# A change to a kernel

A Trainium2 kernel in raw Bass. Each change is traced through the code before it is run; then its result is given, and at the end why.

## The inputs

From the reference program:

~~~python
D_MODEL = 1024
BATCH = 1
SEQ = 256
DEPTH = 1
DEC_BATCH = 1
DEC_SEQ = 64
PAST_LEN = 256
CHUNK = 64
QBLOCK = 128
RMS_EPS = 1e-6
SSM_GROUPS = 32
SSM_GROUP_CH = 16
SSM_WIDTH = SSM_GROUPS * SSM_GROUP_CH
SSM_STATE = 64
DT_MIN = 0.001
DT_MAX = 0.1
MLA_HEADS = 8
QK_NOPE = 64
QK_ROPE = 32
QK_HEAD = QK_NOPE + QK_ROPE
V_HEAD = 64
Q_LORA = 384
KV_LORA = 256
ROPE_BASE = 10000.0
MLA_WIDTH = MLA_HEADS * V_HEAD
MEM_TOKENS = 256
MEM_HEADS = 4
MEM_HEAD = 128
MEM_WIDTH = MEM_HEADS * MEM_HEAD
N_BRANCHES = 3
IN_WIDTH = SSM_WIDTH + Q_LORA + KV_LORA + QK_ROPE + MEM_WIDTH + N_BRANCHES * D_MODEL
N_EXPERT_GROUPS = 4
EXPERTS_PER_GROUP = 8
N_EXPERTS = N_EXPERT_GROUPS * EXPERTS_PER_GROUP
TOP_K_IN_GROUP = 2
EXPERT_FF = 256
kernel_name = "hybrid_s5_mla_memxattn_hiermoe_stream_step"
~~~

The reference program's inputs, by name, type and shape:

~~~text
x_prompt: float32 [1, 256, 1024]
x_sample: float32 [1, 64, 1024]
cache_mla_ckv: float32 [1, 1, 256, 256]
cache_mla_kpe: float32 [1, 1, 256, 32]
cache_ssm_re: float32 [1, 1, 32, 64]
cache_ssm_im: float32 [1, 1, 32, 64]
cache_mem_k: float32 [1, 1, 256, 4, 128]
cache_mem_v: float32 [1, 1, 256, 4, 128]
mem_prompt: float32 [1, 256, 1024]
g_attn: float32 [1, 1024]
w_in: float32 [1, 1024, 4768]
ssm_a_re: float32 [1, 32, 64]
ssm_a_im: float32 [1, 32, 64]
ssm_log_dt: float32 [1, 32]
ssm_b_re: float32 [1, 32, 64, 16]
ssm_b_im: float32 [1, 32, 64, 16]
ssm_c_re: float32 [1, 32, 16, 64]
ssm_c_im: float32 [1, 32, 16, 64]
ssm_d: float32 [1, 512]
w_glu: float32 [1, 512, 2048]
g_qlat: float32 [1, 384]
w_uq: float32 [1, 384, 768]
g_kvlat: float32 [1, 256]
w_ukv: float32 [1, 256, 1024]
g_qn: float32 [1, 96]
g_kn: float32 [1, 96]
w_o_mla: float32 [1, 512, 1024]
g_mem: float32 [1, 1024]
w_mem_kv: float32 [1, 1024, 1024]
g_mqn: float32 [1, 128]
g_mkn: float32 [1, 128]
w_o_mem: float32 [1, 512, 1024]
w_out: float32 [1, 1024, 1024]
g_ffn: float32 [1, 1024]
w_rg: float32 [1, 1024, 4]
b_rg: float32 [1, 4]
w_re: float32 [1, 1024, 32]
b_re: float32 [1, 4, 8]
w_e1: float32 [1, 32, 1024, 256]
w_e3: float32 [1, 32, 1024, 256]
w_e2: float32 [1, 32, 256, 1024]
~~~

## The kernel

This version passes the check below. Parts that the changes do not touch are left out, as marked.

~~~python
import math
from contextlib import ExitStack
import numpy as np
import concourse.bass as bass
from concourse import mybir
F32 = mybir.dt.float32
I32 = mybir.dt.int32
ALU = mybir.AluOpType
ACT = mybir.ActivationFunctionType
AX = mybir.AxisListType
D = 1024
KD = D // 128
# ... lines 13 to 26 left out
NG, EPG = 4, 8
NE, FF = NG * EPG, 256
B = 32
PAIRS, TEAM = NE // 2, 128 // B
TEAMS = NE // TEAM
NJ = (TOK - 1) // B
NOV = (2 * TOK - NE) // B
NBLK = NE + NOV
OV_TEAMS = -(-NOV // TEAM)
FAR = 65536.0
UPS, DOWNS = 7, 6
# ... lines 38 to 50 left out
CONST, NCONST = layout([("ident", 128), ("upper", 128), ("ones", 128), ("iota", 128), ("blocks", NJ),
                        ("teams", TEAMS)])
EARLY, NEARLY = layout([("rope", 3 * 2 * ROPE), ("mask0", 128), ("mask1", 256), ("sel_b", 2), ("sel_c", 4)])
def constants():
# ... lines 55 to 77 left out
    put("teams", np.tile(128 * np.arange(TEAMS), (128, 1)))
# ... lines 79 to 84 left out
def over_d(name, kt, per_tile, slots):
    CHUNKS.extend((f"{name}{g}", kt, per_tile * nd) for g, (d0, nd) in enumerate(groups_of(name)))
    SLOT_OF.extend(slots)
# ... lines 88 to 207 left out
    for n in range(len(KQ_UNITS) + KQ_LAG):
        if n < len(KQ_UNITS):
            put("kq", n)
        if n in (4, 7, 10, 13, 15, 17, 18, 19):
            fill()
        if 0 <= n - NORM_LAG < len(KQ_UNITS):
            put("norm_kq", n - NORM_LAG)
        if n >= KQ_LAG:
            put("kqT", n - KQ_LAG)
    fill(KD)
    fills = [("gateB", d) for d in range(KD)] + [("gateA", d) for d in range(KD)]
    whole = attention("mla", MLA_UNITS, 1)
    fill(1)
    for t in whole:
        put("mla", "OT", t)
    while turn < GP:
        fill(1)
        out.extend(later)
        later.clear()
        start_turn()
    out.extend(later)
    later.clear()
    put("last_y")
    gelu_of(3)
    fill(1)
    put("finals")
    fill(KD)
    for d in range(KD):
        put("outB", d)
    out.extend(later)
    return out
# ... lines 239 to 245 stand in the diff
    return ADDS * (n // len(SUMS)) + sum(len(cs) for _, cs in SUMS[:n % len(SUMS) + 1])
MIDDLE = middle()
NOT_UNITS = ("turn_in", "turn_scan", "turn_back", "norm_qm", "norm_mk", "norm_kq", "norm_ql", "norm_ck",
             "z0", "z1", "z2", "z3", "last_y", "finals")
def emptier(unit):
    if unit[0] in ("mem", "mla"):
        return {"S": "act", "PT": "act", "O": "dve", "OT": "act"}[unit[1]]
    return "dve" if unit[0].startswith("out") else "act"
def units_in_order():
    out = [(("xT", t, g), ("dve", "act")[g]) for t in range(NT) for g in range(2)]
    out += [(("u", 0), "act"), ("par", "act")] + [(("u", m), "act") for m in range(1, 4)]
    out += [(("memT", t, g), "act") for t in range(2) for g in range(2)]
    out += [(step, emptier(step)) for step in MIDDLE if step[0] not in NOT_UNITS]
    for d in range(KD):
        out += [(("glug", d), "act"), (("gluv", d), "dve")]
    for step in TAIL:
        out += [(step + (g,), "act") for g in range(2)] if step[0] == "yT" else [(step, "dve")]
    return out
UNITS = units_in_order()
UNIT_NO = {k: n for n, (k, _) in enumerate(UNITS)}
def last_use():
    out = {f"u{n}": ("u", 2 * n + 1) for n in range(2)}
    out |= {c: (c, NT - 1) for c in ("ql", "kv", "qm0", "qm1")}
    out |= {c: (c, 1) for c in ("mk0", "mk1", "mv0", "mv1")}
    out |= {"ukv": ("kq", 9), "uq": ("kq", len(KQ_UNITS) - 1)}
    for g, (d0, nd) in enumerate(DGROUPS):
        for br in "CB":
            out |= {f"gate{br}{g}": (f"gate{br}", d0 + nd - 1)}
        out |= {f"glu{g}": ("gluv", d0 + nd - 1), f"gateA{g}": ("gateA", d0 + nd - 1), f"wout{g}": ("wout", g, NT - 1)}
    for g, (d0, nd) in enumerate(OGROUPS):
        out |= {f"out{br}{g}": (f"out{br}", d0 + nd - 1) for br in "CB"}
# ... lines 277 to 292 left out
class Steps:
    def __init__(self, eng, own):
        self.eng, self.own, self.count = eng, own, {}
    def mark(self, ins, sem=None, by=1):
        sem = self.own if sem is None else sem
# ... lines 298 to 303 left out
def build(nc, a, o, scratch):
    ctx = ExitStack()
    with ctx:
# ... lines 307 to 324 left out
        (ovcmp,), ov_end = place(at2 + size(hid.shape) + size(hidT.shape) + size(WG.shape), ("ovcmp", [1, NOV, NE]))
# ... lines 326 to 336 left out
        (Ek, ncmp, jcmp, cnt, tp), _ = place(
            at5, ("Ek", [128, 3, NT, NE]), ("ncmp", [128, NE, NJ]), ("jcmp", [128, 2, NT, NJ]), ("cnt", [128, 4, NE]),
            ("tp", [128, 2, NT, NE]))
# ... lines 340 to 342 left out
        (wr, brow, lg, r8, i8, ex4, prod, gf), at7 = place(
            at6, ("wr", [128, KD, NG + NE]), ("brow", [128, NG + NE]), ("lg", [128, NT, 40]), ("r8", [128, 4, NT, 8]),
# ... lines 345 to 352 left out
        (rs, ridg, ovf, ovi), routes_end = place(at_routes, ("rs", [128, 24, NT]), ("ridg", [128, 2, NT, TEAMS]), ("ovf", [1, 2, OV_TEAMS * TEAM]),
                                                 ("ovi", [1, OV_TEAMS * TEAM + 1], I32))
# ... lines 355 to 370 left out
        (gsmall,), _ = place(at12 + size(hT.shape) + size(oTmem.shape), ("gsmall", [128, QL + KVL + 2 * QK + 2 * MD]))
        late = max(at13, at8 + 4 * 16384 + 5 * 8192)
        (uT, gelu, mtmp, mergedT, *W), at14 = place(late, ("uT", [128, 4, TOK]), ("gelu", [128, 2, TOK]), ("mtmp", [128, 2, TOK]),
                                                    ("mergedT", [128, KD, TOK]), *[(f"W{i}", [128, WSLOT]) for i in range(WSLOTS)])
        gsig = gelu
        (s5raw, dtraw), _ = place(late + 10240, ("s5raw", [GP, 5, 128]), ("dtraw", [GP, 2]))
        E13, E2 = [None] * UPS, [None] * DOWNS
        at = at8
        for kind, n in (("up", 0), ("up", 1), ("down", 0), ("down", 1), ("up", 2), ("up", 3), ("down", 2), ("down", 3), ("down", 4)):
            if kind == "up":
                (E13[n],), at = place(at, (f"E13_{n}", [128, 2, KD, FF]))
            else:
                (E2[n],), at = place(at, (f"E2_{n}", [128, 2, D]))
        (E2[5], E13[4], E13[5], E13[6]), at15 = place(late, ("E2_5", [128, 2, D]), *[(f"E13_{n}", [128, 2, KD, FF]) for n in (4, 5, 6)])
        PS = ctx.enter_context(nc.psum_tensor("PS", [128, 8, 512], F32))
        BU, YB, FIRST_ROWS = 5, 7, 5
        LAST_RANKS = len(UNITS) % RING
        def const(name, rows_=128):
            x, y = CONST[name] if name in CONST else EARLY[name]
            return (cst if name in CONST else early)[0:rows_, x:y]
        ident = const("ident")
        rope = const("rope").rearrange("p (n c d) -> p n c d", n=3, c=2)
        g_ql = gsmall[:, 0:QL]
        g_kv = gsmall[:, QL:QL + KVL]
        o1 = QL + KVL
        g_qn, g_kn = gsmall[:, o1:o1 + QK], gsmall[:, o1 + QK:o1 + 2 * QK]
        g_mq, g_mk = gsmall[:, o1 + 2 * QK:o1 + 2 * QK + MD], gsmall[:, o1 + 2 * QK + MD:]
        names = """x0_loaded x1_loaded x2_loaded x_again gx_loaded params_loaded ident_loaded const_loaded early_loaded warm_ready gains_loaded mem_loaded s5_loaded cache_loaded
            gffn_loaded router_loaded psum_full emptied_act emptied_dve sums_ready rstd_ready h_ready mem_ready
            s5_raw_ready s5_scaled s5_mag_ready s5_reduced s5_sin_ready s5_den s5_rden s5_padded s5_angles s5_trig turn_tables
            bu_full bu_free h_state y_full y_skipped y_square y_inner y_tanh z_ready finals_copied finals_full
            finals_out ql_ready ck_ready qm_ready mk_ready scores_max kq_ready gcol_ready gcol_loaded merged h2_ready
            router_ready logits_in logits_exp onehot_ready rank_full chosen ov_ready gated rows_full rows_ready weights_full weights_ready xt_full xt_ready
            ab_full tanh_ready hid_ready ht_full ht_ready y_mm y_dve y_act sum_full sum_added
            ov_w ov_chosen ov_gated ov_rows_full ov_rows_ready ov_weights_full ov_weights_ready ov_xt_full ov_xt_ready ov_ab ov_tanh ov_hid ov_ht_full ov_ht_ready ov_y_mm ov_y_dve ov_sum_full
            ov_added ov_step ov_done stored pe_passed act_step dve_step pool_step dve_moe ov_half""".split()
        s = {n: sem(n) for n in names}
        chunk_loaded = [sem(f"chunk_loaded{i}") for i in range(WSLOTS)]
        up_loaded = [sem(f"up_loaded{i}") for i in range(UPS)]
        down_loaded = [sem(f"down_loaded{i}") for i in range(DOWNS)]
        def bank(key):
            return PS[:, UNIT_NO[key] % RING, :]
        def emptied_at(n):
            who = UNITS[n][1]
            return s["emptied_" + who], sum(1 for _, w in UNITS[:n + 1] if w == who)
        def chunk(name, kt, cols):
            return W[SLOT_OF[CHUNK_NO[name]]][:, 0:kt * cols].rearrange("p (k n) -> p k n", k=kt)
        def chunk_view(name):
            _, kt, cols = CHUNKS[CHUNK_NO[name]]
            return chunk(name, kt, cols)
        def chunk_source(name):
            w_in = a["w_in"][0].rearrange("(p k) n -> p k n", k=KD)
            w_mem = a["w_mem_kv"][0].rearrange("(p k) n -> p k n", k=KD)
            dst = chunk_view(name)
            cols = CHUNKS[CHUNK_NO[name]][2]
            first = {"u0": C_U, "u1": C_U + 256, "ql": C_QL, "kv": C_KV, "qm0": C_QM, "qm1": C_QM + 256}
            if name in first:
                return [(dst, w_in[:, :, first[name]:first[name] + cols])]
            if name[:2] in ("mk", "mv"):
                c = (512 if name[1] == "v" else 0) + 256 * int(name[2])
                return [(dst, w_mem[:, :, c:c + cols])]
            if name == "ukv":
                return [(dst, a["w_ukv"][0].rearrange("(k p) n -> p k n", p=128))]
            if name == "uq":
                return [(dst, a["w_uq"][0].rearrange("(k p) n -> p k n", p=128))]
            d0, nd = groups_of(name)[int(name[-1])]
            if name.startswith("gate"):
                c = C_GATE + D * {"A": BRANCH_A, "B": BRANCH_B, "C": BRANCH_C}[name[4]] + 128 * d0
                return [(dst, w_in[:, :, c:c + cols])]
            if name.startswith("out"):
                w = a["w_o_mem"] if name[3] == "C" else a["w_o_mla"]
# ... lines 442 to 453 left out
        e13_src = [a["w_e1"][0].rearrange("e (p k) n -> p e k n", k=KD), a["w_e3"][0].rearrange("e (p k) n -> p e k n", k=KD)]
        e2_src = a["w_e2"][0].rearrange("e (j p) n -> p e j n", p=128)
# ... lines 456 to 458 left out
        def _(sp):
            st = Steps(sp, None)
            stored = []
            def store(dst, src):
                stored.append(st.mark(sp.dma_start(dst, src), s["stored"], 16))
            def load_chunk(n):
                if FORMER[n] is not None:
# ... lines 466 to 499 left out
                sp.dma_start(gcol[0:NOPE, n:n + 1], a[name][0][0:NOPE].rearrange("(p o) -> p o", o=1),
                             allow_slow_non_contiguous=True).then_inc(s["gcol_loaded"], 16)
            load_chunk(3)
            load_chunk(4)
            for n in range(2):
                r = slice(128 * n, 128 * n + 128)
                sp.dma_start(ckv[:, 2 + n, 0:KVL], a["cache_mla_ckv"][0][0][r, :]).then_inc(s["cache_loaded"], 16)
                sp.dma_start(ckv[:, 2 + n, KVL:], a["cache_mla_kpe"][0][0][r, :]).then_inc(s["cache_loaded"], 16)
                sp.dma_start(mk[:, 1, n, :], a["cache_mem_k"][0][0][r].rearrange("t h d -> t (h d)")).then_inc(s["cache_loaded"], 16)
                sp.dma_start(mv[:, 1, n, :], a["cache_mem_v"][0][0][r].rearrange("t h d -> t (h d)")).then_inc(s["cache_loaded"], 16)
            for n in range(5, CHUNK_NO["kv"] + 1):
                load_chunk(n)
            for t in range(2):
                sp.wait_ge(s["mk_ready"], t + 1)
                sp.wait_ge(*emptied_at(UNIT_NO["mv1", t]))
                store(o["mem_k"][128 * t:128 * t + 128, :], mk[:, 0, t, :])
                store(o["mem_v"][128 * t:128 * t + 128, :], mv[:, 0, t, :])
            for n in range(CHUNK_NO["gateC0"], CHUNK_NO["uq"] + 1):
                load_chunk(n)
            for t, (f, n) in enumerate(TILES):
                sp.wait_ge(s["ck_ready"], t + 1)
                j = KEY_OF_TILE[t]
                store(o["ckv_p"][f:f + n, :] if t < 2 else o["ckv_s"], ckv[0:n, j, 0:KVL])
                store(o["kpe_p"][f:f + n, :] if t < 2 else o["kpe_s"], ckv[0:n, j, KVL:])
            for n in range(CHUNK_NO["outC0"], CHUNK_NO["glu0"]):
                load_chunk(n)
            sp.wait_ge(s["psum_full"], UNIT_NO["mla", "S", len(MLA_UNITS) - 1] + 1)
            for t, (f, n) in enumerate(TILES):
                sp.dma_start(X[0:n, t, :], xp[f:f + n, :] if t < 2 else xs).then_inc(s["x_again"], 16)
            sp.wait_ge(s["h_state"], GP)
            sp.dma_start(grow[:], a["g_ffn"][0].partition_broadcast(128)).then_inc(s["gffn_loaded"], 16)
            sp.wait_ge(s["finals_out"], 1)
# ... lines 532 to 541 stand in the diff
            sp.wait_ge(s["y_skipped"], 4)
            sp.dma_start(wr[:, :, 0:NG], a["w_rg"][0].rearrange("(p k) n -> p k n", k=KD)).then_inc(s["router_loaded"], 16)
            sp.dma_start(wr[:, :, NG:], a["w_re"][0].rearrange("(p k) n -> p k n", k=KD)).then_inc(s["router_loaded"], 16)
            sp.dma_start(gf[:], a["g_ffn"][0].rearrange("(p k) -> p k", k=KD)).then_inc(s["router_loaded"], 16)
            sp.dma_start(brow[:, 0:NG], a["b_rg"][0].partition_broadcast(128)).then_inc(s["router_loaded"], 16)
            sp.dma_start(brow[:, NG:], a["b_re"][0].rearrange("g e -> (g e)").partition_broadcast(128)).then_inc(s["router_loaded"], 16)
            done(("mla", "OT", NT - 1))
            load_up(0)
            load_down(0)
            load_chunk(CHUNK_NO["glu1"])
            load_up(1)
            load_down(1)
            load_chunk(CHUNK_NO["glu2"])
            st.after(stored[-1])
            load_up(2)
            load_up(3)
            load_chunk(CHUNK_NO["wout0"])
            done(("outB", KD - 1))
            load_down(2)
            load_chunk(CHUNK_NO["wout1"])
            load_chunk(CHUNK_NO["wout2"])
            load_down(3)
            load_down(4)
            sp.wait_ge(s["merged"], KD)
            load_down(5)
            done(LAST_WOUT[NT - 1])
            for e in range(4, UPS):
                load_up(e)
            for p in range(PAIRS):
                if 2 * p + UPS < NE:
                    sp.wait_ge(s["ab_full"], p + 1)
                    for e in range(2 * p, min(2 * p + 2, NE - UPS)):
                        load_up(e + UPS)
                if 2 * p + DOWNS < NE:
                    sp.wait_ge(s["y_mm"], p + 1)
                    for e in range(2 * p, min(2 * p + 2, NE - DOWNS)):
# ... lines 578 to 586 stand in the diff
                        for n in range(2):
# ... lines 588 to 597 stand in the diff
            st.after(stored[-1])
        @block.tensor
        def _(pe):
            mm = nc.tensor.matmul
            def begin(key):
                n = UNIT_NO[key]
                if n >= RING:
                    pe.wait_ge(*emptied_at(n - RING))
                return bank(key)
            def end(ins):
                ins.then_inc(s["psum_full"], 1)
            def use(name):
                sem_, value = chunk_loaded_at(name)
                pe.wait_ge(sem_, value)
                return chunk_view(name)
            def emptied(key):
                pe.wait_ge(*emptied_at(UNIT_NO[key]))
            pe.wait_ge(s["warm_ready"], 2)
            for n in range(8):
                mm(PS[:, YB, 0:256], wB[:, 0, 0, :], wB[:, 0, 1:3, :], start=True, stop=True)
            pe.wait_ge(s["ident_loaded"], 16)
            for t, (f, n) in enumerate(TILES):
                for g in range(2):
                    pe.wait_ge(s["h_ready"], 2 * t + g + 1)
                    out = begin(("xT", t, g))
                    for k in range(4):
                        ins = nc.tensor.transpose(out[:, k * n:k * n + n], Hn[0:n, t, 4 * g + k::KD], ident[0:n, 0:n])
                    end(ins)
            def feature_major(key, w, cols, rhs, kt):
                out = begin(key)
                for k in range(kt):
                    ins = mm(out[:, 0:TOK], w[:, k, cols:cols + 128], rhs[:, k, :], start=(k == 0), stop=(k == kt - 1))
# ... lines 630 to 639 left out
            def parameters():
                pe.wait_ge(s["s5_raw_ready"], 1)
                out = begin("par")
# ... lines 643 to 707 left out
            def attention(kind, units, step, m):
# ... lines 709 to 724 left out
                    if step == "S":
                        for x in range(nh):
                            for c in range(parts):
# ... lines 728 to 730 left out
                                else:
                                    k0 = 0 if t < 2 else 256
                                    lhs, rhs = qT[0:QK, h, f:f + n], kT[0:QK, h, k0:k0 + nk]
# ... lines 734 to 838 left out
            def route(t):
# ... lines 840 to 844 left out
                for k in range(KD):
                    ins = mm(out[0:n, 0:NG + NE], yT[:, k, 0:n], wr[:, k, :], start=(k == 0), stop=(k == KD - 1))
                end(ins)
            both = Ek[:, 2]
            def first_ranks():
                pe.wait_ge(s["onehot_ready"], 1)
                pe.wait_ge(s["const_loaded"], 16)
                mm(PS[:, YB, 0:2 * NE], const("upper"), both[:, 0:2, :].rearrange("p t e -> p (t e)"), start=True, stop=False)
                mm(PS[:, YB, NE:2 * NE], const("ones"), both[:, 0, :], start=False, stop=True).then_inc(s["rank_full"], 1)
                for t in range(NT - 1):
                    mm(PS[:, LAST_RANKS, 0:2 * NE], const("ones"), both[:, t:t + 1, :].broadcast_to([128, 2, NE]), start=(t == 0), stop=False)
            def last_ranks():
                pe.wait_ge(s["onehot_ready"], 2)
                mm(PS[:, LAST_RANKS, 0:NE], const("upper", DEC), both[0:DEC, 2, :], start=False, stop=False)
                mm(PS[:, LAST_RANKS, NE:2 * NE], const("ones", DEC), both[0:DEC, 2, :], start=False, stop=True).then_inc(s["rank_full"], 1)
# ... lines 860 to 884 left out
                        first_ranks()
                    rows_turned(*which)
                else:
                    route(*which)
            choose_first((0, 1))
            last_ranks()
            choose_first((2,))
            pe.wait_ge(s["emptied_dve"], sum(1 for _, w in UNITS if w == "dve"))
            pe.wait_ge(s["emptied_act"], sum(1 for _, w in UNITS if w == "act"))
            def row_transposes(full):
                for k in range(KD):
                    ins = nc.tensor.transpose(PS[:, k // 4, 128 * (k % 4):128 * (k % 4) + 128], xg[:, k::KD], ident)
                    if k % 4 == 3:
                        ins.then_inc(full, 1)
            def x_transposes(g):
                pe.wait_ge(s["rows_ready"], 2 * g + 2)
                row_transposes(s["xt_full"])
            def weight_transposes(full):
                for t, (f, n) in enumerate(TILES):
                    ins = nc.tensor.transpose(PS[:, 7, f:f + n], Sg[0:n, t, :], ident[0:n, 0:n])
                ins.then_inc(full, 1)
            def spread(g):
                pe.wait_ge(s["gated"], g + 1)
                if g > 0:
                    pe.wait_ge(s["sum_added"], added_by(len(SUMS) * (g - 1) + 3))
                weight_transposes(s["weights_full"])
            def up(p):
                for e in (2 * p, 2 * p + 1):
                    pe.wait_ge(up_loaded[e % UPS], 32 * (e // UPS + 1))
                pe.wait_ge(s["xt_ready"], 2 * (p // 2) + 1)
                if p >= 2:
                    pe.wait_ge(s["hid_ready"], p - 1)
# ... lines 917 to 922 stand in the diff
                for n, slot in enumerate(slots):
                    for j in range(2):
                        r = 64 * n + B * j
                        ins = mm(PS[r:r + B, 2 + par, 0:FF], xT[:, k, place_ + B * n:place_ + B * n + B],
                                 E13[slot][:, :, k, 128 * j:128 * j + 128], start=(k == 0), stop=(k == KD - 1))
                return ins
            def hid_transpose(p):
                par = p % 2
                pe.wait_ge(s["hid_ready"], p + 1)
                if p > 0:
                    pe.wait_ge(s["ht_ready"], p)
                nc.tensor.transpose(PS[:, 4, 0:128], hid[:, par, :], ident).then_inc(s["ht_full"], 1)
            def down(p):
                for e in (2 * p, 2 * p + 1):
                    pe.wait_ge(down_loaded[e % DOWNS], 16 * (e // DOWNS + 1))
                pe.wait_ge(s["ht_ready"], p + 1)
# ... lines 939 to 947 stand in the diff
                            ins = mm(PS[r:r + B, 5, :], hidT[:, par, 64 * n + B * j:64 * n + B * j + B],
                                     E2[slot][:, j, 512 * c:512 * c + 512], start=(j == 0), stop=(j == 1))
                return ins
            def sum_products(n):
                t, cs = SUMS[n % len(SUMS)]
                f, rows_ = TILES[t]
                for c in cs:
                    r = 64 * c if len(cs) > 1 else 0
                    ins = mm(PS[r:r + rows_, 6 + n % len(SUMS) % 2, :], WG[:, f:f + rows_], yb[:, c, :], start=True, stop=True)
                return ins
            def add_team(g, ns):
                for n in ns:
                    m = len(SUMS) * g + n
                    if n == 0:
                        pe.wait_ge(s["weights_ready"], g + 1)
                        pe.wait_ge(s["y_dve"], 2 * g + 2)
                        pe.wait_ge(s["y_act"], 2 * g + 2)
                        if g > 0:
                            pe.wait_ge(s["sum_added"], ADDS * g)
                    if n >= 2:
                        pe.wait_ge(s["sum_added"], added_by(m - 2))
# ... lines 969 to 974 stand in the diff
                elif p % 2 == 1 and p < PAIRS - 1:
                    choose(p // 2 + 1)
                hid_transpose(p)
                if p > 0 and p % 2 == 0:
                    add_team(p // 2 - 1, range(3, len(SUMS)))
                elif p % 2 == 1 and p < PAIRS - 1:
                    x_transposes(p // 2 + 1)
                if p % 2 == 0:
# ... lines 983 to 993 stand in the diff
                    pe.wait_ge(s["ov_rows_ready"], 2 * i + 2)
                    row_transposes(s["ov_xt_full"])
                    pe.wait_ge(s["ov_gated"], i + 1)
                    weight_transposes(s["ov_weights_full"])
                    pe.wait_ge(s["ov_xt_ready"], 2 * i + 2)
                    pe.wait_ge(s["ov_w"], 16 * 3 * TEAM * i + 16 * 3 * TEAM)
                    for h in range(2):
                        for k in range(KD):
                            ins = up_products(k, [2 * h, 2 * h + 1], 64 * h, h)
                        ins.then_inc(s["ov_ab"], 1)
                        pe.wait_ge(s["ov_hid"], 2 * i + h + 1)
                        nc.tensor.transpose(PS[:, 4, 0:128], hid[:, h, :], ident).then_inc(s["ov_ht_full"], 1)
                        pe.wait_ge(s["ov_ht_ready"], 2 * i + h + 1)
                        if h > 0:
                            pe.wait_ge(s["ov_y_dve"], 2 * i + h)
                        down_products([2 * h, 2 * h + 1], h).then_inc(s["ov_y_mm"], 1)
                    pe.wait_ge(s["ov_weights_ready"], i + 1)
                    pe.wait_ge(s["ov_y_dve"], 2 * i + 2)
                    for n in range(len(SUMS)):
                        if n >= 2:
                            pe.wait_ge(s["ov_added"], ADDS * i + added_by(n - 2))
                        sum_products(n).then_inc(s["ov_sum_full"], 1)
        @block.scalar
        def _(act):
            st = Steps(act, s["act_step"])
            fn = nc.scalar.activation
            junk_at = [None] * 4
            def full(key):
                act.wait_ge(s["psum_full"], UNIT_NO[key] + 1)
                return bank(key)
            def empty(dst, src, func=ACT.Copy, **kw):
# ... lines 1025 to 1060 left out
            for m in range(4):
                empty(uT[:, m, :], full(("u", m))[:, 0:TOK])
                if m == 0:
                    empty(s5par[:].rearrange("p n q -> p (n q)"), full("par")[:, 0:5 * GP])
# ... lines 1065 to 1126 left out
            def query_latents(t):
                f, n = TILES[t]
                if t == 0:
                    act.wait_ge(s["stored"], 16 * 10)
# ... lines 1131 to 1174 left out
            for kind, *which in MIDDLE:
# ... lines 1176 to 1179 left out
                elif kind.startswith("gate"):
                    if (kind, which[0]) == ("gateA", 0):
                        act.wait_ge(s["stored"], 16 * 10)
# ... lines 1183 to 1206 left out
            xT_flat = xT[:].rearrange("p k n -> p (k n)")
            def row_copies(g):
                copies(g, s["rows_full"], xg, s["rows_ready"], *([(s["xt_full"], 2 * g)] if g > 0 else []),
                       banks=0 if g > 0 else FIRST_ROWS)
            def x_copies(g):
                copies(g, s["xt_full"], xT_flat, s["xt_ready"], *([(s["ab_full"], 2 * g)] if g > 0 else []))
            def weight_copy(g):
                act.wait_ge(s["weights_full"], g + 1)
                if g > 0:
                    act.wait_ge(s["sum_full"], len(SUMS) * g)
                fn(WG[:], PS[:, 7, 0:TOK], ACT.Copy).then_inc(s["weights_ready"], 1)
            def gate(p):
                par = p % 2
                act.wait_ge(s["ab_full"], p + 1)
                if p >= 2:
                    act.wait_ge(s["ht_full"], p - 1)
                fn(hid[:, par, :], PS[:, 2 + par, 0:128], ACT.Tanh, scale=0.5).then_inc(s["tanh_ready"], 1)
            def y_copy(p):
                act.wait_ge(s["y_mm"], p + 1)
                if p >= 2 and p % 2 == 0:
                    act.wait_ge(s["sum_full"], len(SUMS) * (p // 2))
                fn(yb[64 * (p % 2):64 * (p % 2) + 64, 1, :], PS[64:128, 5, :], ACT.Copy).then_inc(s["y_act"], 1)
            row_copies(0)
            x_copies(0)
            for p in range(PAIRS):
                gate(p)
                if p % 2 == 0:
                    weight_copy(p // 2)
                elif p < PAIRS - 1:
                    row_copies(p // 2 + 1)
                    x_copies(p // 2 + 1)
# ... lines 1238 to 1245 stand in the diff
                    act.wait_ge(s["ov_xt_full"], 2 * i + 2)
                    for h in range(2):
                        fn(xT_flat[:, 512 * h:512 * h + 512], PS[:, h, :], ACT.Copy).then_inc(s["ov_xt_ready"], 1)
                    act.wait_ge(s["ov_weights_full"], i + 1)
                    fn(WG[:], PS[:, 7, 0:TOK], ACT.Copy).then_inc(s["ov_weights_ready"], 1)
                    for h in range(2):
                        act.wait_ge(s["ov_ab"], 2 * i + h + 1)
                        fn(hid[:, h, :], PS[:, 2 + h, 0:128], ACT.Tanh, scale=0.5).then_inc(s["ov_tanh"], 1)
        @block.vector
        def _(dve):
            st = Steps(dve, s["dve_step"])
            V_ = nc.vector
            def full(key):
                dve.wait_ge(s["psum_full"], UNIT_NO[key] + 1)
                return bank(key)
            def link(ins, sem_=None):
                st.after(st.mark(ins, sem_))
            def norm(key):
                dve.wait_ge(s["rstd_ready"], NORM_NO[key] + 1)
                return rstd[0:norm_rows(key), NORM_NO[key], 0:NORM_HEADS[key[0]]]
            def scaled_rows(dst, src, r, gain, ready):
                V_.scalar_tensor_tensor(dst, src, r, gain, ALU.mult, ALU.mult).then_inc(ready, 1)
            def scaled_heads(rows_, key, heads, gain, ready):
                n = norm_rows(key)
                r = norm(key)
                for h in range(heads):
                    ins = V_.scalar_tensor_tensor(rows_[:, h, :], rows_[:, h, :], r[:, h:h + 1], gain[0:n], ALU.mult, ALU.mult)
                    if h < heads - 1:
                        st.mark(ins)
                return ins
            V_.memset(gcol[NOPE:QK, :], 1.0).then_inc(s["gcol_ready"], 1)
# ... lines 1277 to 1410 left out
            def key_positions():
                dve.wait_ge(s["cache_loaded"], 16 * 8)
                st.after((s["ck_ready"], NT))
                for j0, n, rows_, where in ((0, 2, 128, slice(0, 2)), (2, 2, 128, slice(0, 2)), (4, 1, DEC, slice(2, 3))):
                    x = kpe[0:rows_, j0:j0 + n]
                    link(V_.tensor_tensor(x, ckv[0:rows_, j0:j0 + n, KVL:], g_kn[0:rows_, None, NOPE:].broadcast_to([rows_, n, ROPE]), ALU.mult))
# ... lines 1417 to 1489 left out
            V_.tensor_tensor(wr[:], wr[:], gf[:, :, None].broadcast_to([128, KD, NG + NE]), ALU.mult).then_inc(s["router_ready"], 1)
            link(V_.memset(lg[:], NEG))
            link(V_.memset(ovf[:], float(NE - 1)))
# ... lines 1493 to 1503 left out
            def logits(t):
# ... lines 1505 to 1507 left out
                link(V_.scalar_tensor_tensor(lg[0:n, t, 8:40], src[0:n, NG:NG + NE], r, brow[0:n, NG:], ALU.mult, ALU.add), s["emptied_dve"])
# ... lines 1509 to 1513 left out
            def experts(ts):
# ... lines 1515 to 1536 left out
                link(V_.tensor_tensor(Ek[:, 0:2, ts], const("iota")[:, None, None, 0:NE].broadcast_to([128, 2, nt, NE]),
                                      ek2[:, :, ts, None].broadcast_to([128, 2, nt, NE]), ALU.is_equal))
                V_.tensor_tensor(Ek[:, 2, ts], Ek[:, 0, ts], Ek[:, 1, ts], ALU.add).then_inc(s["onehot_ready"], 1)
            def of_expert(dst, rows_, ts):
                nt = ts.stop - ts.start
                link(V_.tensor_tensor(tp[:, :, ts], Ek[:, 0:2, ts], rows_.broadcast_to([128, 2, nt, NE]), ALU.mult))
                return V_.tensor_reduce(dst, tp[:, :, ts], AX.X, ALU.add)
            def homes(ts, n, ranks):
                dve.wait_ge(s["rank_full"], n)
                if n == 2:
                    st.mark(V_.tensor_copy(n_, PS[:, LAST_RANKS, NE:2 * NE]))
                link(of_expert(rank2[:, :, ts], ranks.rearrange("p (k t e) -> p k t e", k=1, e=NE), ts))
# ... lines 1549 to 1591 left out
            homes(first, 1, PS[:, YB, 0:2 * NE])
# ... lines 1593 to 1600 left out
            homes(last, 2, PS[:, LAST_RANKS, 0:NE])
# ... lines 1602 to 1608 left out
            st.mark(V_.tensor_tensor(ridg[:], wide(home, TEAMS), const("teams")[:, None, None, :].broadcast_to([128, 2, NT, TEAMS]),
                                     ALU.subtract))
            st.mark(V_.tensor_tensor(ncmp[:], n_[:, :, None].broadcast_to([128, NE, NJ]),
                                     const("blocks")[:, None, :].broadcast_to([128, NE, NJ]), ALU.is_gt))
# ... lines 1613 to 1615 left out
            link(V_.tensor_tensor_scan(incl, const("ones")[:, 0:NE], nb, 0.0, ALU.mult, ALU.add))
            link(V_.tensor_tensor(excl, incl, nb, ALU.subtract))
            link(of_expert(ex2, excl[:, None, None, :], slice(0, NT)))
            link(V_.scalar_tensor_tensor(ex2, ex2, float(NE - 1), j2, ALU.add, ALU.add))
# ... lines 1620 to 1625 left out
            link(V_.tensor_tensor(ovcmp[:], incl[0:1, None, :].broadcast_to([1, NOV, NE]),
                                  const("iota")[0:1, 0:NOV, None].broadcast_to([1, NOV, NE]), ALU.is_le))
            link(V_.tensor_reduce(ovf[:, 0, 0:NOV], ovcmp[:], AX.X, ALU.add))
            link(V_.tensor_scalar(ovf[:, 1, :], ovf[:, 0, :], float(NE - 1), None, ALU.min))
            V_.tensor_copy(ovi[:, 0:OV_TEAMS * TEAM], ovf[:, 1, :]).then_inc(s["ov_ready"], 1)
            filled, first = ovcmp[:, 0, 0:OV_TEAMS], ovcmp[:, 1, 0:1]
            link(V_.tensor_scalar(first, incl[0:1, NE - 1:NE], 128.0 / TEAM, None, ALU.mult))
            link(V_.tensor_tensor(filled, const("teams")[0:1, 0:OV_TEAMS], first.broadcast_to([1, OV_TEAMS]), ALU.is_lt))
            link(V_.tensor_reduce(first, filled, AX.X, ALU.add))
            V_.tensor_copy(ovi[:, OV_TEAMS * TEAM:], first).then_inc(s["ov_ready"], 1)
            st.mark(V_.tensor_scalar(rid_ov[:], rid, float(NE * B), None, ALU.subtract))
            dve.sem_inc(s["ov_done"], 1)
            def hidden(p):
                dve.wait_ge(s["tanh_ready"], p + 1)
                hidden_products(p % 2, s["dve_moe"], p, s["hid_ready"])
            def hidden_products(par, half, n, ready):
                h, ab = hid[:, par, :], PS[:, 2 + par, :]
# ... lines 1643 to 1645 left out
            def hid_copy(p):
                par = p % 2
                dve.wait_ge(s["ht_full"], p + 1)
                if p >= 2:
                    dve.wait_ge(s["y_mm"], p - 1)
                V_.tensor_copy(hidT[:, par, :], PS[:, 4, 0:128]).then_inc(s["ht_ready"], 1)
            def y_copy(p):
                dve.wait_ge(s["y_mm"], p + 1)
                if p >= 2 and p % 2 == 0:
                    dve.wait_ge(s["sum_full"], len(SUMS) * (p // 2))
                V_.tensor_copy(yb[64 * (p % 2):64 * (p % 2) + 64, 0, :], PS[0:64, 5, :]).then_inc(s["y_dve"], 1)
            def next_team(g):
                dve.wait_ge(s["rows_full"], 2 * g)
                dve.wait_ge(s["weights_full"], g)
                dve.wait_ge(s["gated"], g)
                x = ridg[:, :, :, g:g + 1]
                choose(x, range(NT))
                weigh(x)
            def sums_of(n):
                t, cs = SUMS[n % len(SUMS)]
                rows_ = TILES[t][1]
                for c in cs:
                    r = 64 * c if len(cs) > 1 else 0
                    x = X[0:rows_, t, 512 * c:512 * c + 512]
                    yield V_.tensor_tensor(x, x, PS[r:r + rows_, 6 + n % len(SUMS) % 2, :], ALU.add)
            def add_team(g, ns):
                for n in ns:
                    m = len(SUMS) * g + n
                    dve.wait_ge(s["sum_full"], m + 1)
                    for ins in sums_of(m):
                        ins.then_inc(s["sum_added"], 1)
            for p in range(PAIRS):
                if p % 2 == 1 and p < PAIRS - 1:
                    next_team(p // 2 + 1)
                hidden(p)
                if p > 0 and p % 2 == 0:
                    add_team(p // 2 - 1, range(3))
                hid_copy(p)
# ... lines 1684 to 1694 stand in the diff
                        first_places(t, x).then_inc(s["ov_step"], 1)
                    dve.wait_ge(s["ov_step"], OV_STEPS * i + 3)
                    for t in range(NT):
                        all_places(t, x).then_inc(s["ov_chosen"], 1)
                    for k in range(2):
                        for t in range(NT):
                            gated_places(k, t, x).then_inc(s["ov_step"], 1)
                    dve.wait_ge(s["ov_step"], OV_STEPS * i + 9)
                    all_gated().then_inc(s["ov_gated"], 1)
                    V_.tensor_scalar(rid_ov[:], rid_ov[:], 128.0, None, ALU.subtract).then_inc(s["ov_step"], 1)
                    for h in range(2):
                        dve.wait_ge(s["ov_tanh"], 2 * i + h + 1)
                        hidden_products(h, s["ov_half"], 2 * i + h, s["ov_hid"])
                        dve.wait_ge(s["ov_ht_full"], 2 * i + h + 1)
                        V_.tensor_copy(hidT[:, h, :], PS[:, 4, 0:128]).then_inc(s["ov_ht_ready"], 1)
                        dve.wait_ge(s["ov_y_mm"], 2 * i + h + 1)
                        V_.tensor_copy(yb[64 * h:64 * h + 64, 0, :], PS[0:64, 5, :]).then_inc(s["ov_step"], 1)
                        V_.tensor_copy(yb[64 * h:64 * h + 64, 1, :], PS[64:128, 5, :]).then_inc(s["ov_y_dve"], 1)
                    dve.wait_ge(s["ov_step"], OV_STEPS * i + OV_STEPS)
                    dve.wait_ge(s["ov_y_dve"], 2 * i + 2)
                    for n in range(len(SUMS)):
                        dve.wait_ge(s["ov_sum_full"], len(SUMS) * i + n + 1)
                        for ins in sums_of(n):
                            ins.then_inc(s["ov_added"], 1)
                    dve.wait_ge(s["ov_added"], ADDS * i + ADDS)
                    dve.sem_inc(s["ov_done"], 1)
        @block.gpsimd
        def _(pool):
            st = Steps(pool, s["pool_step"])
            g_ = nc.gpsimd
            def link(ins, sem_=None):
                st.after(st.mark(ins, sem_))
# ... lines 1727 to 1738 left out
            pool.wait_ge(*emptied_at(UNIT_NO["par"]))
# ... lines 1740 to 1839 left out
~~~

## The check

Each version is built for the chip and then run in the instruction-level simulator with its race detector on. The run must end, and the outputs must be finite and agree with the reference within bounds. A version can fail by a data race, a semaphore race, a deadlock, NaN or inf, wrong values, a read of memory that it has not written, or a refusal by the build. The simulator fills memory that was never written with NaN and refuses most reads of bytes that still belong to an earlier tile.

## Change 1, to the kernel above

~~~diff
--- before.py
+++ after.py
@@ -239,7 +239,7 @@
 TAIL = [("wout", 0, 0), ("wout", 1, 0), ("wout", 2, 0), ("wout", 0, 1), ("yT", 0), ("wout", 1, 1), ("route", 0),
         ("wout", 2, 1), ("wout", 2, 2), ("yT", 1), ("wout", 1, 2), ("route", 1), ("wout", 0, 2), ("yT", 2), ("route", 2)]
 LAST_WOUT = [("wout", 2, 0), ("wout", 2, 1), ("wout", 0, 2)]
-SUMS = [(0, (0,)), (0, (1,)), (1, (0,)), (1, (1,)), (2, (0, 1))]
+SUMS = [(2, (0, 1)), (0, (0,)), (0, (1,)), (1, (0,)), (1, (1,))]
 ADDS = sum(len(cs) for _, cs in SUMS)
 OV_STEPS = 3 + 6 + 1 + 2
 def added_by(n):
@@ -532,10 +532,12 @@
             for n, name in enumerate(("sre_p", "sim_p", "sre_s", "sim_s")):
                 store(o[name], finrow[:, n, :])
             def load_up(e):
-                for n in range(2):
-                    sp.dma_start(E13[e % UPS][:, n, :, :], e13_src[n][:, e, :, :]).then_inc(up_loaded[e % UPS], 16)
+                for k0, k1 in ((0, KD),) if e < NE - 1 else ((0, KD // 2), (KD // 2, KD)):
+                    for n in range(2):
+                        sp.dma_start(E13[e % UPS][:, n, k0:k1, :], e13_src[n][:, e, k0:k1, :]).then_inc(up_loaded[e % UPS], 16)
             def load_down(e):
-                sp.dma_start(E2[e % DOWNS][:], e2_src[:, e, :, :]).then_inc(down_loaded[e % DOWNS], 16)
+                for j0, j1 in ((0, 2),) if e < NE - 1 else ((0, 1), (1, 2)):
+                    sp.dma_start(E2[e % DOWNS][:, j0:j1, :], e2_src[:, e, j0:j1, :]).then_inc(down_loaded[e % DOWNS], 16)
             def done(key):
                 sp.wait_ge(s["psum_full"], UNIT_NO[key] + 1)
             load_chunk(CHUNK_NO["glu0"])
@@ -578,9 +580,9 @@
                         load_down(e + DOWNS)
             sp.wait_ge(s["ov_ready"], 2)
             teams = sp.value_load(ovi[0:1, OV_TEAMS * TEAM:], min_val=0, max_val=OV_TEAMS)
-            with sp.Fori(0, OV_TEAMS) as i:
-                with sp.If(i < teams):
-                    sp.wait_ge(s["y_mm"], PAIRS)
+            with sp.If(teams > 0):
+                sp.wait_ge(s["y_mm"], PAIRS)
+                with sp.Fori(0, OV_TEAMS) as i:
                     sp.wait_ge(s["ov_done"], i + 1)
                     for b in range(TEAM):
                         e = sp.value_load(ovi[0:1, bass.ds(TEAM * i + b, 1)], min_val=0, max_val=NE - 1)
@@ -588,10 +590,10 @@
                             sp.dma_start(E13[b][:, n, :, :], e13_src[n][:, bass.ds(e, 1), :, :].rearrange("p e k n -> p (e k) n"))\
                                 .then_inc(s["ov_w"], 16)
                         sp.dma_start(E2[b][:], e2_src[:, bass.ds(e, 1), :, :].rearrange("p e k n -> p (e k) n")).then_inc(s["ov_w"], 16)
-            sp.wait_ge(s["ov_done"], teams + 1)
+                sp.wait_ge(s["ov_done"], OV_TEAMS + 1)
             for n, (t, cs) in enumerate(SUMS):
                 f, rows_ = TILES[t]
-                sp.wait_ge(s["sum_added"], ADDS * (TEAMS - 1) + min(n + len(cs), ADDS))
+                sp.wait_ge(s["sum_added"], added_by(len(SUMS) * (TEAMS - 1) + n))
                 dst = o["y_p"][f:f + rows_, :] if t < 2 else o["y_s"]
                 c0, c1 = 512 * cs[0], 512 * cs[-1] + 512
                 store(dst[:, c0:c1], X[0:rows_, t, c0:c1])
@@ -917,6 +919,8 @@
                 for k in range(KD):
                     if k == 4:
                         pe.wait_ge(s["xt_ready"], 2 * (p // 2) + 2)
+                        if p == PAIRS - 1:
+                            pe.wait_ge(up_loaded[(NE - 1) % UPS], 32 * ((NE - 1) // UPS + 2))
                     ins = up_products(k, [(2 * p + n) % UPS for n in range(2)], 64 * (p % 2), p % 2)
                 ins.then_inc(s["ab_full"], 1)
             def up_products(k, slots, place_, par):
@@ -939,9 +943,12 @@
                 if p > 0:
                     pe.wait_ge(s["y_dve"], p)
                     pe.wait_ge(s["y_act"], p)
-                down_products([(2 * p + n) % DOWNS for n in range(2)], p % 2).then_inc(s["y_mm"], 1)
-            def down_products(slots, par):
+                second = (down_loaded[(NE - 1) % DOWNS], 16 * ((NE - 1) // DOWNS + 2)) if p == PAIRS - 1 else None
+                down_products([(2 * p + n) % DOWNS for n in range(2)], p % 2, second).then_inc(s["y_mm"], 1)
+            def down_products(slots, par, second=None):
                 for j in range(2):
+                    if j == 1 and second is not None:
+                        pe.wait_ge(*second)
                     for c in range(2):
                         for n, slot in enumerate(slots):
                             r = 64 * c + B * n
@@ -969,6 +976,9 @@
                     sum_products(m).then_inc(s["sum_full"], 1)
             x_transposes(0)
             for p in range(PAIRS):
+                if p == PAIRS - 1:
+                    pe.wait_ge(s["ov_ready"], 2)
+                    teams = pe.value_load(ovi[0:1, OV_TEAMS * TEAM:], min_val=0, max_val=OV_TEAMS)
                 up(p)
                 if p > 0 and p % 2 == 0:
                     add_team(p // 2 - 1, range(3))
@@ -983,11 +993,9 @@
                     spread(p // 2)
                 down(p)
             add_team(TEAMS - 1, range(len(SUMS)))
-            pe.wait_ge(s["sum_added"], ADDS * TEAMS)
-            pe.wait_ge(s["ov_ready"], 2)
-            teams = pe.value_load(ovi[0:1, OV_TEAMS * TEAM:], min_val=0, max_val=OV_TEAMS)
-            with pe.Fori(0, OV_TEAMS) as i:
-                with pe.If(i < teams):
+            with pe.If(teams > 0):
+                pe.wait_ge(s["sum_added"], ADDS * TEAMS)
+                with pe.Fori(0, OV_TEAMS) as i:
                     pe.wait_ge(s["ov_chosen"], NT * i + NT)
                     pe.sem_inc(s["pe_passed"], 1)
                     rows_done(0, range(NT), s["ov_rows_full"])
@@ -1238,8 +1246,8 @@
                 y_copy(p)
             act.wait_ge(s["ov_ready"], 2)
             teams = act.value_load(ovi[0:1, OV_TEAMS * TEAM:], min_val=0, max_val=OV_TEAMS)
-            with act.Fori(0, OV_TEAMS) as i:
-                with act.If(i < teams):
+            with act.If(teams > 0):
+                with act.Fori(0, OV_TEAMS) as i:
                     act.wait_ge(s["ov_rows_full"], 2 * i + 2)
                     for h in range(2):
                         fn(xg[:, 512 * h:512 * h + 512], PS[:, h, :], ACT.Copy).then_inc(s["ov_rows_ready"], 1)
@@ -1684,11 +1692,12 @@
                 if p > 0 and p % 2 == 0:
                     add_team(p // 2 - 1, range(3, len(SUMS)))
                 y_copy(p)
+            dve.wait_ge(s["ov_ready"], 2)
+            teams = dve.value_load(ovi[0:1, OV_TEAMS * TEAM:], min_val=0, max_val=OV_TEAMS)
             add_team(TEAMS - 1, range(len(SUMS)))
-            dve.wait_ge(s["sum_added"], ADDS * TEAMS)
-            teams = dve.value_load(ovi[0:1, OV_TEAMS * TEAM:], min_val=0, max_val=OV_TEAMS)
-            with dve.Fori(0, OV_TEAMS) as i:
-                with dve.If(i < teams):
+            with dve.If(teams > 0):
+                dve.wait_ge(s["sum_added"], ADDS * TEAMS)
+                with dve.Fori(0, OV_TEAMS) as i:
                     dve.wait_ge(s["ov_done"], i + 1)
                     x = rid_ov[:, :, :, None]
                     for t in range(NT):
~~~

### Trace

1. The hunks in order:
   - `SUMS`: the tile 2 entry moves from last to first. This touches PSUM banks 6 and 7, `sum_full`, `sum_added` and the `added_by` values of all entries but the last.
   - `load_up` and `load_down`: expert 31 is fetched in halves, with four DMAs on `up_loaded[3]` and two on `down_loaded[1]`.
   - SP overflow: `If(teams > 0)` encloses a full `Fori`; the `ov_done` wait becomes constant and moves inside. The final stores wait on `added_by`.
   - PE `up`: an extra wait at k == 4 for p = 15.
   - PE `down`: an extra wait at j == 1 for p = 15.
   - PE: `teams` is loaded before `up(15)`, and the overflow loop is wrapped in the `If`.
   - ACT: the overflow loop is wrapped the same way.
   - DVE: `ov_ready` wait and value load before the last `add_team`; loop wrapped, with the `sum_added` wait inside the `If`.

2. Sum order. The entry lengths are now 2, 1, 1, 1, 1, so ADDS = 6 and `added_by(0..4)` = 2, 3, 4, 5, 6. The banks `6 + n % 5 % 2` are 6, 7, 6, 7, 6. Does n = 2 overwrite bank 6 while tile 2 is still being added? It waits `added_by(m - 2)`, which is 2 in team 0 and covers both half additions of n = 0. n = 3 waits for 3 and n = 4 for 4. n = 0 of team g waits `ADDS * g`, so n = 4 of the previous team has been added. Bank 6 is safe.

3. Bank 7 is shared with `weight_transposes`. `spread(g)` waits `added_by(5*(g-1)+3)`, which is 6(g-1)+5 and covers n = 3, the last user of bank 7. For g = 1 the value is 5. DVE issues sums 0 to 2 (4 additions) before `hid_copy` and sum 3 after it. PE issues `hid_transpose` before `spread`, so no cycle forms. WG is overwritten only after `weight_copy` sees `sum_full` at 5g. This closes.

4. Tile 2 operands: `r = 64 * c` places c = 0 on partitions 0-63 and c = 1 on 64-127 of one bank, 64 rows each. The Trainium skill's PSUM page says `first_mm` clears only the quadrants written, so the two `start=True` products do not disturb each other. These are the same operands as when this entry was last, in the same bank 6.

5. Final stores: the waits are 42 + 2, 3, 4, 5, 6 with TEAMS = 8. The first covers both halves of X tile 2, and its store takes columns 0 to 1024. Each later wait covers one more half of tiles 0 and 1. The values match the additions.

6. Overflow loop. TOK is 320, NOV = (640-32)/32 = 19 and OV_TEAMS = 5. Any positive `teams` now runs five trips. Can unused trips add rubbish? `ovf` is clamped to NE-1 and its column 19 comes from `memset(ovf, NE-1)`, so the loads stay in range. The positions no team holds select no token, as far as the printed one-hot use shows; the bodies of `first_places` and `all_places` are left out. `ov_w` reaches 16*12*5 = 960, and the PE's wait on trip 4 is 192*4 + 192 = 960.

7. `ov_done` starts at 1 through `dve.sem_inc` and gains 1 a trip, reaching 6; SP waits `OV_TEAMS + 1` = 6. With `teams` = 0 every engine skips, and SP is left with the `sum_added` waits that order X. The removed `sum_added` waits on PE and DVE protected only overflow work, and stand again inside the `If`. SP overwrites E13[0..3] and E2[0..3] only after `y_mm` reaches PAIRS, so every regular product has been issued and finished.

8. `teams` on DVE and PE: both now wait `ov_ready` at 2, raised by the two `tensor_copy` writes of `ovi`. Both increments precede DVE's expert loop, so neither wait can hang and the bytes are written.

9. Expert 31, gate/up halves. Slot 31 % 7 = 3 holds experts 3, 10, 17, 24 and 31. The first four give 4*32 = 128. Expert 31 gives four increments of 16, for a total of 192. In `up(15)` the first wait is `up_loaded[e % UPS], 32 * (e // UPS + 1)` = 32*5 = 160; at k == 4 it is 32*6 = 192. The totals agree, so there is no hang.

10. Which DMAs does 160 stand for? Issue order is (k 0-3, n 0), (k 0-3, n 1), (k 4-7, n 0), (k 4-7, n 1), with no wait between them, all raising `up_loaded[3]`. The intent is that the first two make 160. Does queue order guarantee it? The Trainium skill's DMA page states that completion is not FIFO per issuing engine, and that two DMAs in flight sharing one semaphore let a later one's early engine increments fill the count. So 160 can be reached with 32 counts taken from any of the four, including both second halves, while k 0-3 is still landing. The products k = 0..3 would then read E13[3] bytes still being written or belonging to expert 24. No printed line adds another wait before them.

11. Down halves. Slot 31 % 6 = 1 holds 1, 7, 13, 19, 25 and 31. The first five make 80. The first wait is 16*6 = 96 and the second 16*7 = 112. Two DMAs, j = 0 and j = 1, run together on that semaphore, and 96 can be met by either, or by a mixture. This is the same fault as step 10.

12. Comparison with other loads: an ordinary expert's two DMAs in `load_up` are waited for at their full sum, and the next load into that slot follows `ab_full`. Those waits have one set of increments that can meet them. The waits 160 and 96 are the only partial counts introduced by the change.

13. Weighing: the sum reorder, the whole-loop `If` and the stores close on their counts. The partial waits in `up(15)` and `down(15)` can be met by different increments on every run, because expert 31 is always loaded this way. The forecast is a semaphore race, first at `up_loaded[3]` reaching 160. The remaining doubt is whether the detector treats DMAs of one queue as completing in order.

Verdict before the run: it fails with a semaphore race (chance of passing: 14 in 100).

### Result

The version failed with a semaphore race.

~~~text
SemaphoreRace: PE (I-3239) waits for semaphore $213 up_loaded3 >= 160, which can be met by SP (I-420) (incremented it to 144), SP (I-421) (incremented it to 160) and also by SP (I-422) (incremented it to 176), SP (I-423) (incremented it to 192): on hardware the wait may pass after either.
~~~

## Trying a fix

Step 10 found it: expert 31's DMAs all raise `up_loaded3`, so SP's I-420 and I-421, or I-422 and I-423, can meet PE's wait (I-3239) for 160. Step 11 gives the same slip on `down_loaded[1]`. The second halves need semaphores of their own.

~~~diff
--- before.py
+++ after.py
@@ -404,5 +404,5 @@
             ab_full tanh_ready hid_ready ht_full ht_ready y_mm y_dve y_act sum_full sum_added
             ov_w ov_chosen ov_gated ov_rows_full ov_rows_ready ov_weights_full ov_weights_ready ov_xt_full ov_xt_ready ov_ab ov_tanh ov_hid ov_ht_full ov_ht_ready ov_y_mm ov_y_dve ov_sum_full
-            ov_added ov_step ov_done stored pe_passed act_step dve_step pool_step dve_moe ov_half""".split()
+            ov_added ov_step ov_done stored pe_passed act_step dve_step pool_step dve_moe ov_half last_up last_down""".split()
         s = {n: sem(n) for n in names}
         chunk_loaded = [sem(f"chunk_loaded{i}") for i in range(WSLOTS)]
@@ -535,8 +535,10 @@
                 for k0, k1 in ((0, KD),) if e < NE - 1 else ((0, KD // 2), (KD // 2, KD)):
                     for n in range(2):
-                        sp.dma_start(E13[e % UPS][:, n, k0:k1, :], e13_src[n][:, e, k0:k1, :]).then_inc(up_loaded[e % UPS], 16)
+                        sp.dma_start(E13[e % UPS][:, n, k0:k1, :], e13_src[n][:, e, k0:k1, :])\
+                            .then_inc(up_loaded[e % UPS] if k0 == 0 else s["last_up"], 16)
             def load_down(e):
                 for j0, j1 in ((0, 2),) if e < NE - 1 else ((0, 1), (1, 2)):
-                    sp.dma_start(E2[e % DOWNS][:, j0:j1, :], e2_src[:, e, j0:j1, :]).then_inc(down_loaded[e % DOWNS], 16)
+                    sp.dma_start(E2[e % DOWNS][:, j0:j1, :], e2_src[:, e, j0:j1, :])\
+                        .then_inc(down_loaded[e % DOWNS] if j0 == 0 else s["last_down"], 16)
             def done(key):
                 sp.wait_ge(s["psum_full"], UNIT_NO[key] + 1)
@@ -921,5 +923,5 @@
                         pe.wait_ge(s["xt_ready"], 2 * (p // 2) + 2)
                         if p == PAIRS - 1:
-                            pe.wait_ge(up_loaded[(NE - 1) % UPS], 32 * ((NE - 1) // UPS + 2))
+                            pe.wait_ge(s["last_up"], 32)
                     ins = up_products(k, [(2 * p + n) % UPS for n in range(2)], 64 * (p % 2), p % 2)
                 ins.then_inc(s["ab_full"], 1)
@@ -944,5 +946,5 @@
                     pe.wait_ge(s["y_dve"], p)
                     pe.wait_ge(s["y_act"], p)
-                second = (down_loaded[(NE - 1) % DOWNS], 16 * ((NE - 1) // DOWNS + 2)) if p == PAIRS - 1 else None
+                second = (s["last_down"], 16) if p == PAIRS - 1 else None
                 down_products([(2 * p + n) % DOWNS for n in range(2)], p % 2, second).then_inc(s["y_mm"], 1)
             def down_products(slots, par, second=None):
~~~

Slot 3 now ends at 160 on `up_loaded[3]` and slot 1 at 96 on `down_loaded[1]`, each met only by first halves. `last_up` reaches 32 and `last_down` 16, the full sums of the second halves, so no wait can hang. Two more semaphores must fit in the 256 on the core, of which some are reserved; `up_loaded3` was number 213. The first message may have hidden a fault in the overflow loops, whose bodies are partly left out, but the counts close there. Chance of passing: 87 in 100.

The patched version passed the check.

The run confirms that the patched version passes; it was not run on a chip. The patch cures the race and keeps the early start on expert 31's first halves, at the price of two semaphores. "each met only by first halves" holds for the last 32 of 160 and the last 16 of 96; earlier experts supply 128 and 80. That "the counts close there" rests partly on left-out lines, as the forecast half admits. The `down_loaded[1]` mend was not tested alone.

## Why change 1 failed

The deciding rule is in the Trainium skill's DMA page: completion is not FIFO per issuing engine, and DMAs in flight on one semaphore can fill each other's counts. Before the change PE waited for the full sum of an expert's loads, and a slot was loaded again only after `ab_full` or `y_mm`.

A chip could be harmed: the products for k 0 to 3 could read bytes not yet landed, and that page reports stale reads on trn2 from such sharing. This kernel was not run there.

The trace in hindsight. The forecast was right. Step 10 decided it, on the arithmetic of step 9.

The result settles step 13's doubt for this wait: the checker does not take the increments of these four DMAs issued by SP as landing in order. Step 11's second fault is sound by the code, though the message does not name it and no run showed it by itself.

Step 6 rested partly on the left-out bodies of `first_places` and `all_places`. The patched version leaves the other changes as they were, so the sum order, the stores and the `If` pass the check with it.

To carry over. When one load is split into several DMAs in flight so that a consumer can start early, check for every partial wait that each increment of its semaphore which it does not count is ordered after the wait, or after the increments that it does count. Where the other DMAs can be in flight beside the counted ones, as here, a semaphore of their own settles it. The issue order of DMAs sharing a semaphore does not say which of them produced a count below the full sum.
